# A change to a kernel

A Trainium2 kernel in raw Bass. Each change is traced through the code before it is run; then its result is given, and at the end why.

## The inputs

From the reference program:

~~~python
D_MODEL = 1024
BATCH = 1
SEQ = 256
DEPTH = 1
CHUNK = 64
D_MIX = D_MODEL
N_GROUPS = 4
GROUP_W = D_MIX // N_GROUPS
HEAD_DIM = 64
FOX_HEADS = GROUP_W // HEAD_DIM
FOX_DH = HEAD_DIM
Q_BLOCK = 128
FOX_BIAS_INIT = 2.0
GDN_HEADS = GROUP_W // HEAD_DIM
GDN_DK = HEAD_DIM
GDN_DV = HEAD_DIM
GDN_CONV = 4
HG_HEADS = GROUP_W // HEAD_DIM
HG_DK = HEAD_DIM
HG_DV = HEAD_DIM
HG_KW = HG_HEADS * HG_DK
GLA_HEADS = GROUP_W // HEAD_DIM
GLA_DV = HEAD_DIM
GLA_DK = HEAD_DIM // 2
GLA_KW = GLA_HEADS * GLA_DK
GLA_RANK = 16
GLA_NORM = 16.0
LA_BLOCK = 16
D_FF = ((8 * D_MODEL // 3 + 255) // 256) * 256
FFN_CONV = 3
EPS = 1e-6
IN_SIZES = (
    3 * GROUP_W, FOX_HEADS,
    3 * GROUP_W, GDN_HEADS, GDN_HEADS, GROUP_W,
    HG_KW, HG_KW, GROUP_W, GROUP_W,
    2 * GLA_KW, GROUP_W, GLA_RANK, GROUP_W,
)
IN_COLS = sum(IN_SIZES)
DEPTH_2 = 2
N_A_LAYERS = DEPTH_2 // 2
N_B_LAYERS = DEPTH_2 - N_A_LAYERS
CONV_WIDTH = 3
N_HEADS = 8
HEAD_DIM_2 = D_MODEL // (2 * N_HEADS)
def setup_inputs(seed=0):
    out = dict(first_inputs(seed))
    for name, value in second_inputs(seed + 1).items():
        if name != "x":
            out[name + "_2"] = value
    return out
def setup_inputs(seed=0):
    import zlib
    import numpy as np
    out = dict(_drawn_inputs(seed))
    spreads = {}
    factors = {'fox_b_f': 67.952, 'gla_b_gk': 3.324, 'ffn_conv_b': 2.87, 'g_pre_ple_2': 4.64}
    for name, (base, spread) in spreads.items():
        noise = np.random.default_rng([zlib.crc32(name.encode()), seed]).standard_normal(out[name].shape)
        drawn = base * np.exp(spread * noise) if base else spread * noise
        out[name] = jnp.asarray(drawn.astype(out[name].dtype))
    for name, factor in factors.items():
        out[name] = (out[name] * factor).astype(out[name].dtype)
    return out
~~~

## The kernel

This version passes the check below. Parts that the changes do not touch are left out, as marked.

~~~python
import math
from contextlib import ExitStack
import numpy as np
import concourse.bass as bass
from concourse import mybir
F = mybir.dt.float32
R = mybir.dt.float32r
I32 = mybir.dt.int32
ALU = mybir.AluOpType
ACT = mybir.ActivationFunctionType
AX = mybir.AxisListType.X
P = 128
TOK = 256
TT = TOK // P
D = 1024
KC = D // P
BLK = 2048
RING = 3
# ... lines 19 to 29 left out
STEP = {}
N_BLOCKS = 0
for _name, _n in (("mix_in", 15), ("mix_out", 4), ("ffn0", 3 * PAIRS), ("sc_in", 12), ("sc_out", 4),
                  ("ffn1", 3 * PAIRS), ("ple_proj0", 1), ("ple_gate0", 4), ("att", 12), ("att_out", 4), ("ffn2", 3 * PAIRS), ("ple_proj1", 1), ("ple_gate1", 4)):
    STEP[_name] = N_BLOCKS
# ... lines 35 to 44 left out
MASKS = ("e1", "e2", "e4", "e8", "e16", "e32", "e64", "after", "tri", "ones", "tri_again",
# ... lines 46 to 65 left out
T_PARTS = 5
# ... lines 67 to 71 left out
ONCE = {
# ... lines 73 to 75 left out
    "fox_by_act": ("fox_squares", "fox_rstd", "fox_copied"),
    "gdn_by_dve": ("gdn_sums", "gdn_normed"),
    "fox_by_dve": ("fox_sums", "fox_normed"),
    "decay_by_act": ("decay", "decay_t", "mt_ready"),
    "grams": ("decay_logs", "qk_gram", "decay_turned", "m_turned"),
    "bias_by_act": ("bias_rows", "lambda_exps"),
# ... lines 82 to 91 stand in the diff
N_DIST = 384
BIAS_ROWS = 33
def build(nc, weights, small_in, x_in, masks_in, ident_in, channel_in, row_in, w_gk_in, p_in, table_in,
          onehot_in, last_gain_in, out):
    PER_KEY = N_HEADS * N_DIST
    bias_dram = nc.dram_tensor("bias_by_distance", (N_HEADS, N_DIST), F, kind="Internal").ap()
    bias_by_key = nc.dram_tensor("bias_by_key", (P, PER_KEY), F, kind="Internal").ap()
    with ExitStack() as ctx:
        sems = {}
        def sem(name):
            if name not in sems:
                sems[name] = ctx.enter_context(nc.semaphore(name))
            return sems[name]
# ... lines 105 to 122 left out
        ones_r = sb("ones", [P, P], R)
        ones = ones_r[:, :].bitcast(F)
# ... lines 125 to 209 left out
        PS = ctx.enter_context(nc.psum_tensor("PS", [P, 8, 512], F))
        sq4 = xn.rearrange("p t n -> p (t n)").rearrange("p (b n) -> p b n", b=4)
# ... lines 212 to 236 left out
        sum_y = place([P, 512])
# ... lines 238 to 269 left out
        def half_sign(name):
            at = ("even", "minus_even_plus_odd").index(name)
# ... lines 272 to 295 left out
        def rows_of_chunk(c):
            return slice(c * CHUNK, (c + 1) * CHUNK)
# ... lines 298 to 300 left out
        QUARTERS = [slice(HALF * q, HALF * (q + 1)) for q in range(4)]
# ... lines 302 to 314 left out
        hi_ready, lo_ready, block_used = sem("hi_ready"), sem("lo_ready"), sem("block_used")
        bank_summed, x_chunk = sem("bank_summed"), sem("x_chunk")
# ... lines 317 to 321 left out
        def bank_sum(u, i):
            return sum(SUMS_OF_ROW[:u]) + i
        def y_square(q, i):
            return sum(SQUARES_OF_POST[:q]) + i
        def y_sum(q, i=1):
            return sum(SUMS_OF_POST[:q]) + i
# ... lines 328 to 334 left out
        def _(sp):
            sp.dma_start(channel[:, 0:KC], channel_in[:, 0:KC]).then_inc(sem("gains_loaded"), 16)
            for b in range(4):
                sp.dma_start(x[:, 2 * b:2 * b + 2, :], x_in[:, 2 * b:2 * b + 2, :]).then_inc(sem(f"x_loaded{b}"), 16)
                quarter = slice(b * BLK // 4, (b + 1) * BLK // 4)
# ... lines 340 to 343 left out
            for half, done in enumerate((sem("half_loaded"), raw_loaded[2])):
                part = slice(half * BLK // 2, (half + 1) * BLK // 2)
                sp.dma_start(raw[:, 2, part], weights[1][:, part]).then_inc(done, 16)
# ... lines 347 to 351 left out
            def weights_in_pieces(n):
                sp.wait_ge(lo_ready, n - RING + 1)
                for piece in range(3):
                    rows = slice(32 * piece, 32 * piece + 32)
# ... lines 356 to 378 left out
            for b in range(4):
                t, half = divmod(b, 2)
                sp.wait_ge(x_chunk, 7 * KC + b + 1)
                sp.dma_start(out[t * P:(t + 1) * P, half * 512:(half + 1) * 512], by_quarter[:, b, :]).then_inc(sem("stored"), 16)
            sp.wait_ge(sem("stored"), 16 * 4)
        @block.gpsimd
        def _(pool):
            own, count = sem("pool_own"), [0]
            def link(ins):
                count[0] += 1
                ins.then_inc(own, 1)
                pool.wait_ge(own, count[0])
            pool.memset(eps[:, :], EPS).then_inc(once("eps_set")[0], 1)
            pool.memset(ones[:, :], 1.0).then_inc(once("ones_set")[0], 1)
            pool.memset(zeros_r[:, :].bitcast(F), 0.0).then_inc(once("zeros")[0], 1)
            pool.wait_ge(sem("mix_done"), 1)
            link(pool.memset(table, NEG))
# ... lines 396 to 411 left out
        def _(pe):
# ... lines 413 to 417 left out
            def columns(n0, slot, bank, operand, channel_major=True, middle=(), chunks=None):
                block_ready(n0)
                a_hi, a_lo = operand
                for f in range(2):
# ... lines 422 to 424 left out
                    for k in range(KC):
# ... lines 426 to 434 left out
                        else:
                            tok = slice(f * P, (f + 1) * P)
                            at = slice(k * 256, (k + 1) * 256)
# ... lines 438 to 442 left out
                last.then_inc(block_used, 1)
            def wide_columns(n0, slot, bank):
# ... lines 445 to 451 left out
                last.then_inc(block_used, 1)
            def add(o, lhs, rhs, start=False, stop=False):
                return pe.matmul(o, lhs, rhs, start=start, stop=stop, skip_group_check=True)
            def columns_by_chunk(p, n0, banks, operand):
                a_hi, a_lo = operand
                high, low = [(k, 0) for k in range(KC)], [(k, 1) for k in range(KC)]
                order = [chunk for pair in zip(high, low) for chunk in pair]
                if p in LED:
                    order = high[0:4] + low[0:1] + high[4:5] + low[1:4] + high[5:6] + low[4:6] + high[6:7] + low[6:7] + high[7:8] + low[7:8]
                for k, lo in order:
                    pe.wait_ge(lo_chunk if lo else hi_chunk, chunk_at(p, k))
                    for j, bank in enumerate(banks):
# ... lines 464 to 466 left out
                        for f in range(2):
                            at = k * 256 + f * P
                            o = PS[:, bank, f * TOK:(f + 1) * TOK]
                            if lo:
                                last = add(o, w_hi[:, slot, at:at + P], a_lo[:, k, :], False, k == KC - 1)
                                if k == KC - 1 and f == 1:
                                    last.then_inc(block_used, 1)
# ... lines 474 to 476 left out
            def columns_by_part(n0, bank, low_last, middle, chunks=None):
# ... lines 478 to 490 left out
                if low_last:
# ... lines 492 to 494 left out
                    part(w_hi, True, last=True).then_inc(block_used, 1)
                else:
# ... lines 497 to 499 left out
                    part(w_lo, False, last=True).then_inc(block_used, 1)
            def channel_rows(n0, slot, operand, k0, first, final, bank_of=lambda c: c // 2, signal=True, at_chunk=None,
                             order=range(KC), signals=(1, 3, 5)):
                block_ready(n0)
                a_hi, a_lo = operand
                for c in order:
                    if at_chunk:
                        at_chunk(c)
                    o = PS[:, bank_of(c), (c % 2) * TOK:(c % 2 + 1) * TOK]
                    for kk in range(2):
                        at = kk * D + c * P
                        ws_hi, ws_lo = w_hi[:, slot, at:at + P], w_lo[:, slot, at:at + P]
                        add(o, ws_hi, a_hi[:, k0 + kk, :], first and kk == 0 and c % 2 == 0)
                        add(o, ws_hi, a_lo[:, k0 + kk, :])
                        last = add(o, ws_lo, a_hi[:, k0 + kk, :], False, final and kk == 1)
                    if final and signal and c in signals:
                        last.then_inc(bank_summed, 1)
                last.then_inc(block_used, 1)
            def last_rows(n, operand, q, k0=6):
# ... lines 519 to 525 stand in the diff
            def mean_of_x(p, bank, total, by_token=False):
                if p == 0:
                    pe.wait_ge(*once("zeros"))
                pe.wait_ge(sem("x_sum"), p + 1)
                last = add(PS[:, bank, 0:TOK], ones[:, :], total[:, 0:TOK], True, True)
                if by_token:
                    for t in range(TT):
                        last = add(PS[:, bank, TOK + 2 * t:TOK + 2 * t + 2], total[:, t * P:(t + 1) * P], ones[:, 0:2], False, True)
                last.then_inc(sem("x_ms"), 1)
            def mean_of_rounded(p, bank):
                pe.wait_ge(sem("x_sum"), p + 1)
                add(PS[:, bank, 0:TOK], ones_r[:, :], sum_hi[:, :], True)
                add(PS[:, bank, 0:TOK], ones_r[:, :], sum_lo[:, :], False, True).then_inc(sem("x_ms"), 1)
            def mean_of_y(q):
                o = PS[:, 7, 0:TOK]
                pe.wait_ge(sem("y_sum"), y_sum(q))
                if q in (1, 4):
# ... lines 543 to 552 stand in the diff
                o = PS[:, 7, 0:TOK]
                chunk = lambda c: sq4[:, c // 2, (c % 2) * TOK:(c % 2 + 1) * TOK]
                for c in range(KC):
                    if c < 6:
                        pe.wait_ge(sem("y_squares"), y_square(q, c // 2 + 1))
                    else:
                        pe.wait_ge(sem("last_y_squares"), c - 5)
                    last = add(o, ones[:, :], chunk(c), c == 0, c == KC - 1)
                last.then_inc(sem("y_ms"), 1)
            def last_layer(p, q):
                def token_major(slot, operand, k0, b, bank, first, final, high=True, low=True):
                    t, half = divmod(b, 2)
                    tok = slice(t * P, (t + 1) * P)
                    o = PS[:, bank, :]
                    for kk in range(2):
                        at = slice(kk * D + half * 512, kk * D + (half + 1) * 512)
                        hi, lo = (a[:, k0 + kk, tok] for a in operand)
# ... lines 570 to 575 left out
                n = STEP["ple_proj1"]
# ... lines 577 to 583 left out
                last.then_inc(block_used, 1)
                n = STEP["ple_gate1"]
                gate = lambda j, b: token_major((n + j) % RING, operand_of(p + 1), 2 * j, b, b, j == 0, j == 3)
                for j in range(2):
# ... lines 588 to 594 left out
                    last.then_inc(block_used, 1)
                def mean_by_token():
                    pe.wait_ge(sem("x_sum"), p + 2)
                    pe.wait_ge(sem("proj_copied"), 2)
                    for t in range(TT):
                        last = add(PS[:, 4, 2 * t:2 * t + 2], sum_x[:, t * P:(t + 1) * P], ones[:, 0:2], t == 0, True)
                    last.then_inc(sem("x_ms"), 1)
                def turn_x(b):
                    t, half = divmod(b, 2)
                    for c in range(4):
                        last = pe.transpose(PS[:, 4 + b, c * P:(c + 1) * P], x[:, 4 * half + c, t * P:(t + 1) * P], ident[:, :])
# ... lines 606 to 616 left out
                gate(3, 0).then_inc(bank_summed, 1)
                gate(3, 1).then_inc(bank_summed, 1)
# ... lines 619 to 624 left out
                gate(3, 2).then_inc(bank_summed, 1)
                gate(2, 3)
                gate(3, 3).then_inc(bank_summed, 1)
# ... lines 628 to 643 left out
            def first_columns():
                def small_products(k):
                    if k == 0:
                        block_ready(0)
                    at = slice(k * SMALL, (k + 1) * SMALL)
# ... lines 649 to 652 left out
                    if k == KC - 1:
                        last.then_inc(block_used, 1)
                for k in range(KC):
                    if k % 2 == 0 and k < 6:
                        pe.wait_ge(sem("quarter_lo"), k // 2 + 1)
                    for lo in range(2):
# ... lines 659 to 662 left out
                        for f in range(2):
                            at = slice(k * 256 + f * P, k * 256 + (f + 1) * P)
# ... lines 665 to 673 left out
                last.then_inc(block_used, 1)
# ... lines 675 to 687 left out
            def project(n, f, ks=range(KC)):
# ... lines 689 to 696 left out
                tok = slice(f * P, (f + 1) * P)
                for k in ks:
# ... lines 699 to 707 left out
                    else:
                        at = slice(k * 256, (k + 1) * 256)
# ... lines 710 to 713 left out
                if f == 1 and ks[-1] == KC - 1:
                    last.then_inc(block_used, 1)
# ... lines 716 to 782 left out
            def gdn_xcx(lv):
# ... lines 784 to 789 left out
                for u in range(8):
                    for even, odd in (QUARTERS[0:2], QUARTERS[2:4]):
                        mm(block_at(0, u, even), y_gd[odd, u, :], inv_t[odd, u, :])
                        last = mm(block_at(0, u, odd), ident[odd, odd], inv_t[odd, u, :])
# ... lines 794 to 809 left out
            def gdn_state_in(c):
                t, half = divmod(c, 2)
# ... lines 812 to 823 left out
            def gdn_state_out(c):
                t, half = divmod(c, 2)
# ... lines 826 to 1029 left out
            def ffn(f, p):
# ... lines 1031 to 1035 left out
                def triple(n, at, pairs_done, odd):
# ... lines 1037 to 1041 left out
                    channel_rows(n + 2, slot(at + 2), hid[odd], 0, False, False)
# ... lines 1043 to 1048 left out
                channel_rows(n0 + 6, slot(6), hid[0], 0, True, False)
# ... lines 1050 to 1053 left out
                channel_rows(n0 + 31, slot(31), hid[1], 0, False, False)
# ... lines 1055 to 1057 left out
                else:
                    channel_rows(n0 + 32, slot(32), hid[0], 0, False, True)
            ffn(0, 1)
            n0 = STEP["sc_in"]
# ... lines 1062 to 1083 left out
            for j in range(4):
                n = STEP["sc_out"] + j
# ... lines 1086 to 1090 left out
                if j < 3:
                    channel_rows(n, n % RING, (act_hi, act_lo), 2 * j, j == 0, False)
            last_rows(n, (act_hi, act_lo), 0)
            mean_of_y(0)
            def ffn_and_ple(layer, p, q):
# ... lines 1096 to 1105 left out
                n = STEP[f"ple_proj{layer}"]
                channel_rows(n, n % RING, (p_hi, p_lo), 0, True, True, lambda c: 4 + c // 2, False, mean_and_last_chunks)
# ... lines 1108 to 1110 left out
                for j in range(4):
                    n = STEP[f"ple_gate{layer}"] + j
                    pe.wait_ge(hi_chunk, chunk_at(p + 1, 2 * j + 1))
                    pe.wait_ge(lo_chunk, chunk_at(p + 1, 2 * j + 1))
                    channel_rows(n, n % RING, (h_hi, h_lo), 2 * j, j == 0, j == 3, at_chunk=y_read if j == 0 else None)
# ... lines 1116 to 1121 left out
            def logits(h):
# ... lines 1123 to 1125 left out
                for m in range(2):
                    r = slice(64 * m, 64 * m + 64)
# ... lines 1128 to 1160 left out
            n0 = STEP["att"]
# ... lines 1162 to 1190 left out
            for j, hook in enumerate((first_out, second_out, None, None)):
                n = STEP["att_out"] + j
# ... lines 1193 to 1195 left out
                if j < 3:
                    channel_rows(n, n % RING, (h_hi, h_lo), 2 * j, j == 0, False, at_chunk=hook)
# ... lines 1198 to 1201 left out
        def _(act):
            own, count = sem("act_own"), [0]
            def mark(ins):
                count[0] += 1
                ins.then_inc(own, 1)
            def link(ins):
                mark(ins)
                act.wait_ge(own, count[0])
            def split(n, slot, lap, steady=True):
                act.wait_ge(raw_loaded[slot], 16 * lap)
                if steady:
                    act.wait_ge(block_used, n - (RING - 1))
# ... lines 1214 to 1217 left out
            def prepare(p, splits_between=()):
                hi = operand_of(p)[0]
                for b in range(4):
# ... lines 1221 to 1224 left out
                    act.activation(sq4[:, b, :], flat(x[:, 2 * b:2 * b + 2, :]), ACT.Square).then_inc(sem("x_squares"), 1)
                    for n in splits_between[b:b + 1]:
                        ahead(n)
            def prepare_led(p):
# ... lines 1229 to 1232 left out
                def square(b, updates):
                    act.wait_ge(x_chunk, row + updates)
                    act.activation(sq4[:, b, :], flat(x[:, 2 * b:2 * b + 2, :]), ACT.Square).then_inc(sem("x_squares"), 1)
# ... lines 1236 to 1238 left out
                square(1, 4)
                square(0, 5)
                high(5, 6)
                square(2, 6)
                high(6, 7)
                high(7, 8)
                square(3, 8)
            def first_chunks():
                for b in range(4):
# ... lines 1248 to 1250 left out
                    quarter = slice(b * BLK // 4, (b + 1) * BLK // 4)
# ... lines 1252 to 1258 left out
                    act.activation(sq4[:, b, :], flat(x[:, 2 * b:2 * b + 2, :]), ACT.Square).then_inc(sem("x_squares"), 1)
# ... lines 1260 to 1263 left out
            def rstd_x(p, bank, dst, squared=None):
# ... lines 1265 to 1269 left out
                    mark(act.activation(part, PS[:, bank, at:at + n], ACT.Ln, scale=1.0 / D, bias=eps[:, :]))
                    at += n
                act.wait_ge(own, count[0])
                if squared is not None:
                    mark(act.activation(squared, dst, ACT.Exp, scale=-1.0))
                    act.wait_ge(own, count[0])
                for part in parts:
                    ins = act.activation(part, part, ACT.Exp, scale=-0.5)
                ins.then_inc(sem("x_rstd"), 1)
# ... lines 1279 to 1287 stand in the diff
                act.activation(first_x, x[:, 0, :], ACT.Identity, scale=ch(PREP[p]))
                act.activation(second_x, x[:, 1, :], ACT.Identity, scale=ch(PREP[p], 1))
                act.activation(first_gain, ch("post", KC * q), ACT.Identity, scale=ch(PREP[p]))
                act.activation(second_gain, ch("post", KC * q + 1), ACT.Identity, scale=ch(PREP[p], 1))
            def rstd_y(q):
                act.wait_ge(sem("y_ms"), q + 1)
                link(act.activation(r_y, PS[:, 7, 0:TOK], ACT.Ln, scale=1.0 / D, bias=eps[:, :]))
# ... lines 1295 to 1307 left out
            def tokens_from(n):
                act.wait_ge(block_used, n + 1)
# ... lines 1310 to 1321 left out
            def gates():
# ... lines 1323 to 1329 left out
                link(act.activation(gate_l, gate_z, ACT.Abs))
                link(act.activation(gate_l, gate_l, ACT.Exp, scale=-1.0))
# ... lines 1332 to 1334 left out
            def gate_exps():
# ... lines 1336 to 1338 left out
                for hh in range(2):
                    a = slice(64 * hh, 64 * hh + 64)
# ... lines 1341 to 1346 left out
            def log_sigmoid(dst, k):
                s = sq[:, (k - 1) * 512:(k - 1) * 512 + dst.shape[1] * dst.shape[2]].rearrange("p (t n) -> p t n", t=TT)
                link(act.activation(s, dst, ACT.Abs))
                link(act.activation(s, s, ACT.Exp, scale=-1.0))
# ... lines 1351 to 1363 left out
            def gdn_squares():
                act.wait_ge(sem("gdn_token_major"), 1)
                act.wait_ge(sem("gk_read"), 1)
                act.activation(sq, PS[:, 0:2, :].rearrange("p b n -> p (b n)"), ACT.Square).then_inc(once("gdn_squares")[0], 1)
            def rstd16(ready, done, scale, n=16):
                act.wait_ge(*once(ready))
                s = stat[:, 8:8 + n]
                link(act.activation(s, s, ACT.Ln, scale=scale, bias=eps[:, :]))
                act.activation(s, s, ACT.Exp, scale=-0.5).then_inc(once(done)[0], 1)
# ... lines 1373 to 1400 left out
            def heads_squares(k):
                if k == 0:
                    act.wait_ge(sem("group_out"), 2)
                    act.activation(sq.rearrange("p (t n) -> p t n", t=TT), xn[:, :, 0:2 * GROUP], ACT.Square) \
                        .then_inc(sem("group_squares"), 1)
                else:
                    act.wait_ge(sem("la_out"), 1)
                    act.activation(sq, PS[:, 6:8, :].rearrange("p b n -> p (b n)"), ACT.Square) \
                        .then_inc(sem("group_squares"), 1)
            def heads_rstd(k):
                act.wait_ge(sem("group_sums"), k + 1)
                s = stat[:, 8:24]
                link(act.activation(s, s, ACT.Ln, scale=1.0 / DH, bias=eps[:, :]))
# ... lines 1414 to 1420 left out
            def fox_squares():
                projected(act, "fox_q")
                projected(act, "fox_k")
                act.activation(sq.rearrange("p (t s n) -> p t s n", t=TT, s=2), tokm[:, :, 0:2, :], ACT.Square) \
# ... lines 1425 to 1550 left out
            def ffn(f, p):
                n0 = STEP[f"ffn{f}"]
# ... lines 1553 to 1555 left out
                def last_tap(dst, src, q, half, ready):
                    for c in range(2):
                        col = q * 2 + (half * FT + c)
# ... lines 1559 to 1562 left out
                def low_part(bank, n_used, copied):
                    act.wait_ge(block_used, n_used)
# ... lines 1565 to 1575 left out
                def hid_part(q, odd):
                    act.wait_ge(sem("hidden_ready"), q + (PAIRS * f + 1))
                    act.activation(hid[odd][0], hidden, ACT.Copy).then_inc(sem("hidden_hi"), 1)
                def triple(q, n_base, step, i, odd):
# ... lines 1580 to 1586 left out
                    hid_part(q, odd)
# ... lines 1588 to 1616 left out
            n0 = STEP["sc_in"]
            def low_part(bank, n_used, copied):
                act.wait_ge(block_used, n_used)
# ... lines 1620 to 1640 left out
                    ahead(n + 2)
                if i:
                    low_part(SC_BANKS[i][2], n + 3, WIDE + 3 * i)
                act.wait_ge(sem("sc_gated"), i + 1)
                act.activation(act_hi[:, 2 * i:2 * i + 2, :], hidden, ACT.Copy).then_inc(sem("sc_hi"), 1)
            for j in range(4):
                ahead(STEP["sc_out"] + j)
            act.wait_ge(*once("bias_by_head"))
            act.activation(bias_row, PS[0:N_HEADS, 5, 0:N_DIST], ACT.Copy).then_inc(once("bias_rows")[0], 1)
            squares_of_y(2, 0, STEP["sc_out"] + 4)
            first_operand(3, 0)
            rstd_y(0)
            prepare_led(3)
            def ffn_and_ple(layer, p, q):
                ffn(1 + layer, p)
                squares_of_y(p, q, STEP[f"ffn{1 + layer}"] + 3 * PAIRS)
                rstd_y(q)
                n = STEP[f"ple_gate{layer}"]
                prepare(p + 1, (n - 1, n))
                act.wait_ge(block_used, n)
# ... lines 1661 to 1691 left out
            def last_products(q):
                z = (s_gate, hidden, y_gate, y_up)
                def gate_sigmoid(b):
                    act.wait_ge(bank_summed, bank_sum(7, b + 1))
                    at = TOK + 2 * (b // 2)
                    act.activation(flat(z[b]), PS[:, b, :], ACT.Sigmoid, scale=r_x[:, at:at + 1]).then_inc(sem("gate_sigmoid"), 1)
                def square(b):
                    act.wait_ge(sem("ple_product"), 5 + b + 1)
                    act.activation(sq4[:, b, :], by_quarter[:, b, :], ACT.Square, accum_out=sum_of_squares[:, b:b + 1]) \
                        .then_inc(sem("y_squares"), 1)
                def rstd(t):
                    act.wait_ge(sem("y_squares"), y_square(q, 2 * t + 2))
                    act.wait_ge(sem("y_sum"), y_sum(q, t + 1))
                    r = norm_r[:, t:t + 1]
                    link(act.activation(r, sum_of_squares[:, 2 * t + 1:2 * t + 2], ACT.Ln, scale=1.0 / D, bias=norm_bias[:, t:t + 1]))
# ... lines 1707 to 1710 left out
                square(0)
                square(1)
                gate_sigmoid(2)
                square(2)
# ... lines 1715 to 1717 left out
                square(3)
                rstd(1)
            def product_squares(b):
                act.wait_ge(sem("ple_product"), b + 1)
                act.activation(sq4[:, b, :], flat(prod[:, 2 * b:2 * b + 2, :]), ACT.Square).then_inc(sem("y_squares"), 1)
            ffn_and_ple(0, 3, 1)
            prepare_led(5)
            a0 = STEP["att"]
# ... lines 1726 to 1742 left out
            def values(j):
                idx = ATT_ORDER.index(("v", j))
                act.wait_ge(block_used, a0 + idx + 1)
# ... lines 1746 to 1749 left out
            def head_squares(j):
                act.wait_ge(sem("heads_out"), j + 1)
                act.activation(head_sq[:, j % 2, 0, :], PS[:, (2, 2, 5, 4)[j], :], ACT.Square)
                act.activation(sq4[:, j, :], PS[:, (2, 2, 5, 4)[j], :], ACT.Square).then_inc(sem("head_squares"), 1)
            def head_rstd(j):
                act.wait_ge(sem("head_ms"), j + 1)
                s = sq4[:, j, :]
                link(act.activation(s, PS[:, (3, 3, 6, 7)[j], :], ACT.Ln, scale=1.0 / P, bias=eps[:, :]))
                act.activation(s, s, ACT.Exp, scale=-0.5).then_inc(sem("head_rstd"), 1)
            def head_hi(j):
                if j == 0:
                    act.wait_ge(block_used, a0 + 9)
# ... lines 1762 to 1804 left out
            ahead(a0 + 12)
            copy_weights(7)
            head_rstd(2)
            ahead(a0 + 13)
            head_hi(2)
            head_squares(3)
            head_rstd(3)
            head_hi(3)
            ahead(a0 + 14)
            ahead(a0 + 15)
            squares_of_y(5, 3, STEP["att_out"] + 4)
            first_operand(6, 3)
            rstd_y(3)
            prepare_led(6)
            ffn_and_ple(1, 6, 4)
        @block.vector
        def _(dve):
            own, count = sem("dve_own"), [0]
            def mark(ins):
                count[0] += 1
                ins.then_inc(own, 1)
            def settle():
                dve.wait_ge(own, count[0])
            def link(ins):
                mark(ins)
                settle()
# ... lines 1831 to 1846 left out
            def sum_of_x(p, dst):
                dve.wait_ge(sem("x_squares"), 4 * p + 2)
                link(tt(dst, sq4[:, 0, :], sq4[:, 1, :], ALU.add))
                dve.wait_ge(sem("x_squares"), 4 * p + 3)
                link(tt(dst, dst, sq4[:, 2, :], ALU.add))
                dve.wait_ge(sem("x_squares"), 4 * p + 4)
                mark(tt(dst, dst, sq4[:, 3, :], ALU.add))
# ... lines 1854 to 1856 left out
            def fold_rounded(dst):
# ... lines 1858 to 1860 left out
                link(tt(near, near, far, ALU.add))
# ... lines 1862 to 1867 left out
            for b in range(4):
                quarter = slice(b * BLK // 4, (b + 1) * BLK // 4)
# ... lines 1870 to 1890 left out
            dve.wait_ge(block_used, 1)
            tt(small_t, PS[0:SMALL, 7, 0:TOK], r_1[0:SMALL, :], ALU.mult).then_inc(sem("proj_bank_read0"), 1)
            def sigmoid_rest(v):
                link(ts(v, v, 1.0, None, ALU.add))
# ... lines 1895 to 1924 left out
            def gk_logs():
# ... lines 1926 to 1928 left out
                link(stt(la[:, :, 2, :], la[:, :, 2, :], 0.0, s, ALU.min, ALU.subtract))
# ... lines 1930 to 1934 left out
            def gdn_scale(s, n):
                dve.wait_ge(block_used, n + 1)
# ... lines 1937 to 1949 left out
            def hg_queries():
                n = BLOCK_OF["hg_q"]
                dve.wait_ge(block_used, n + 1)
                tt(chm[:, 6:8, :], pair(bank_of_block(n)), units(r_1, 2), ALU.mult).then_inc(sem(f"proj_bank_read{n % 2}"), 1)
            def gla_queries_and_keys():
                n = BLOCK_OF["gla_qk"]
                dve.wait_ge(block_used, n + 1)
# ... lines 1957 to 1962 left out
            def gdn_norms():
                dve.wait_ge(*once("gdn_rstd"))
                link(ts(stat[:, 8:16], stat[:, 8:16], DH ** -0.5, None, ALU.mult))
# ... lines 1966 to 1992 left out
            def gdn_first_inverse():
# ... lines 1994 to 1998 left out
                link(tt(inv, units(block_mask("eye"), 8), inv, ALU.subtract))
                tt(inv, inv, inv_t, ALU.subtract).then_inc(sem("inv_ready"), 1)
            def gdn_first_turned():
# ... lines 2002 to 2009 left out
                link(tt(inv_t, units(block_mask("eye"), 8), inv_t, ALU.subtract))
# ... lines 2011 to 2014 left out
            def gdn_xcx(lv):
# ... lines 2016 to 2022 left out
                mark(ts(inv_full[:, :, 0:HALF], inv_t, half_sign("even"), None, ALU.mult))
# ... lines 2024 to 2029 left out
            def gdn_state_in(c):
                t, half = divmod(c, 2)
                r = slice(64 * half, 64 * half + 64)
# ... lines 2033 to 2035 left out
                for hh in range(2):
                    us = slice(t * 4 + hh, t * 4 + hh + 3, 2)
# ... lines 2038 to 2040 left out
            def gdn_state_out(c):
                t, half = divmod(c, 2)
                dve.wait_ge(sem("chunk_done"), c + 1)
                for r in range(2):
                    s = state[:, r, :]
                    ins = stt(s, s, e_last[:, t, half, r:r + 1], PS[:, 2, r * DH:(r + 1) * DH], ALU.mult, ALU.add)
# ... lines 2047 to 2052 left out
            def fox_and_gdn_norm():
# ... lines 2054 to 2056 left out
                link(tt(v, v, s, ALU.mult))
# ... lines 2058 to 2140 left out
            def la_all():
                three = lambda v, b: v.rearrange("p (m two n) -> p m two n", two=2, n=b)
# ... lines 2143 to 2147 left out
                def operand(lv):
# ... lines 2149 to 2152 left out
                    w, z = three(w_lv[:, lv % 4, :], b), three(z_lv[:, lv % 2, :], b)
                    if lv >= 2:
                        dve.wait_ge(sem("pairs"), lv)
                    mark(tt(z[:, :, 0, :], w[:, :, 0, :], three(k3, b)[:, :, 0, :], ALU.mult))
                    tt(z[:, :, 1, :], w[:, :, 1, :], three(q3, b)[:, :, 1, :], ALU.mult).then_inc(sem("level_operand"), 1)
# ... lines 2158 to 2169 left out
                operand(0)
                for lv in range(8):
                    if lv < 7:
                        operand(lv + 1)
# ... lines 2174 to 2187 left out
            def half_lo(n, half):
                dve.wait_ge(hi_ready, n + 1)
                part = slice(half * BLK // 2, (half + 1) * BLK // 2)
                ins = tt(w_lo[:, n % RING, part], raw[:, n % RING, part], w_hi[:, n % RING, part].bitcast(F), ALU.subtract)
                if half:
# ... lines 2193 to 2262 left out
            def chunk_done(u, c, n_used):
                if c < 6:
                    dve.wait_ge(bank_summed, bank_sum(u, c // 2 + 1))
                else:
                    dve.wait_ge(block_used, n_used)
            def add_residual(u, n_used):
                def update(c):
                    chunk_done(u, c, n_used)
# ... lines 2271 to 2277 left out
                ahead(n_used - 1)
# ... lines 2279 to 2287 left out
            def add_post(u, q, y, banks_first=False, between=None):
                scaled, done = sem("y_scaled"), [T_PARTS * q]
                dve.wait_ge(sem("y_rstd"), q + 1)
                def scale(b, half=None):
                    if half is None:
                        tt(y_scaled[b], y(b), units(r_y, 2), ALU.mult).then_inc(scaled, 1)
                    else:
                        tt(y_scaled[b][:, half, :], y(b)[:, half, :], r_y, ALU.mult).then_inc(scaled, 1)
# ... lines 2296 to 2343 left out
            def led_chunks(u, q, y, scale, update):
# ... lines 2345 to 2374 left out
                scale(3)
                lo(4)
                update(6)
                lo(5)
                update(7)
                lo(6)
# ... lines 2381 to 2395 stand in the diff
                link(tt(total, total, sq4[:, 3, 0:TOK], ALU.add))
                dve.wait_ge(sem("y_squares"), y_square(q, 4))
                link(tt(bank_2, sq4[:, 2, 0:TOK], sq4[:, 2, TOK:512], ALU.add))
                link(tt(total, total, bank_2, ALU.add))
                dve.wait_ge(sem("y_squares"), y_square(q, 5))
                tt(total, total, sq4[:, 3, TOK:512], ALU.add).then_inc(done, 1)
            add_residual(0, STEP["mix_out"] + 4)
# ... lines 2403 to 2411 left out
            def ffn(f, p):
                n0 = STEP[f"ffn{f}"]
# ... lines 2414 to 2416 left out
                def read(z, bank, done, q, n_used):
                    dve.wait_ge(block_used, n_used)
                    tt(z, pair(bank), units(r_x[:, 0:TOK], 2), ALU.mult).then_inc(done, 1)
                    dve.wait_ge(done, q + (PAIRS * f + 1))
                def read_wide(z, bank, done, q, n_used, copied):
                    dve.wait_ge(block_used, n_used)
# ... lines 2423 to 2425 left out
                    tt(z, z, units(r_x[:, 0:TOK], 2), ALU.mult).then_inc(done, 1)
                    dve.wait_ge(done, q + (PAIRS * f + 1))
# ... lines 2428 to 2438 left out
                def hid_part(q, odd):
                    dve.wait_ge(sem("hidden_hi"), q + (PAIRS * f + 1))
                    tt(hid[odd][1], hidden, hid[odd][0].bitcast(F), ALU.subtract).then_inc(sem("hidden_split"), 1)
                def triple(q, n_base, step, i, odd):
# ... lines 2443 to 2449 left out
                    hid_part(q, odd)
# ... lines 2451 to 2482 left out
            add_residual(1, STEP["ffn0"] + 3 * PAIRS)
            n0 = STEP["sc_in"]
            def add_parts(z, bank, n_used, copied):
                dve.wait_ge(block_used, n_used)
# ... lines 2487 to 2489 left out
            for i in range(4):
                n = n0 + 3 * i
                ahead(n)
                if i == 0:
# ... lines 2494 to 2496 left out
                    dve.wait_ge(block_used, n + 1)
                    tt(s_gate, pair(SC_BANKS[0][0]), units(r_x2, 2), ALU.mult).then_inc(sem("sc_gc"), 1)
                    dve.wait_ge(sem("sc_gc"), 1)
                    dve.wait_ge(block_used, n + 2)
# ... lines 2501 to 2518 left out
                dve.wait_ge(block_used, n + 3)
                if i == 0:
                    link(tt(z_gate, pair(SC_BANKS[0][2]), units(r_x[:, 0:TOK], 2), ALU.mult))
                else:
                    add_parts(z_gate, SC_BANKS[i][2], n + 3, WIDE + 3 * i)
                    link(tt(z_gate, z_gate, units(r_x[:, 0:TOK], 2), ALU.mult))
# ... lines 2525 to 2528 left out
            for j in range(4):
                ahead(STEP["sc_out"] + j)
            sum_of_y(0)
            add_post(2, 0, pair)
            def ffn_and_ple(layer, p, q):
                ffn(1 + layer, p)
                n = STEP[f"ple_gate{layer}"]
# ... lines 2536 to 2546 left out
                def read(b, half=None):
                    c = 2 * b + 1 if half is None else 2 * b + half
                    chunk_done(row, c, n + 4)
                    if half is None:
                        ins = tt(z[b], pair(b), units(r_x[:, 0:TOK], 2), ALU.mult)
                    else:
                        ins = tt(z[b][:, half, :], pair(b)[:, half, :], r_x[:, 0:TOK], ALU.mult)
                    ins.then_inc(sem("ple_z"), 1)
                def product(b, half=None):
                    dve.wait_ge(sem("gate_sigmoid"), 5 * layer + (b + 1 if half is None else b + half + 1))
                    if half is None:
                        ins = tt(prod[:, 2 * b:2 * b + 2, :], z[b], pair(4 + b), ALU.mult)
                    else:
                        ins = tt(prod[:, 6 + half, :], z[b][:, half, :], proj_67[:, half * TOK:(half + 1) * TOK], ALU.mult)
# ... lines 2561 to 2565 left out
                def last_square(half):
                    dve.wait_ge(sem("ple_product"), 4 + half)
                    v = prod[:, 6 + half, :]
                    tt(sq4[:, 3, half * TOK:(half + 1) * TOK], v, v, ALU.mult).then_inc(sem("last_y_squares"), 1)
                slot = (n + 5) % RING
                dve.wait_ge(raw_loaded[slot], 16 * ((n + 5) // RING + 1))
                dve.wait_ge(block_used, n + 5 - (RING - 1))
# ... lines 2573 to 2587 left out
            def last_products(z, q):
# ... lines 2589 to 2595 left out
                def bias(t):
                    dve.wait_ge(sem("y_squares"), y_square(q, 2 * t + 1))
                    ts(norm_bias[:, t:t + 1], sum_of_squares[:, 2 * t:2 * t + 1], 1.0 / D, EPS, ALU.mult, ALU.add) \
                        .then_inc(sem("y_sum"), 1)
# ... lines 2600 to 2621 left out
            ahead(STEP["att"])
# ... lines 2623 to 2627 left out
            def lambda_sums():
                lv4 = rows("lambda", 256).rearrange("p (a b d) -> p a b d", a=2, b=2)
                lj = lg1[0].rearrange("p a n -> p (a n)")[:, 0:P].rearrange("p (a d) -> p a d", a=2)
                link(tt(lj, lv4[:, :, 0, :], lv4[:, :, 1, :], ALU.mult))
                dve.tensor_reduce(lam[:, 0:2], lj, AX, ALU.add).then_inc(sem("lambda_sums"), 1)
            def lambda_minus():
                dve.wait_ge(*once("lambda_exps"))
                link(tt(lam[:, 2:3], lam[:, 1:2], lam[:, 0:1], ALU.subtract))
                link(ts(lam[:, 3:4], lam[:, 2:3], -LAMBDA_INIT, None, ALU.add))
            a0 = STEP["att"]
            def keys(j):
                idx = ATT_ORDER.index(("k", j))
                dve.wait_ge(block_used, a0 + idx + 1)
                tt(k_t[:, 2 * j:2 * j + 2, :], pair(ATT_BANK[idx]), units(r_x[:, 0:TOK], 2), ALU.mult).then_inc(sem("kq_read"), 1)
            def queries(j):
                idx = ATT_ORDER.index(("q", j))
                dve.wait_ge(block_used, a0 + idx + 1)
# ... lines 2645 to 2673 left out
            def head_norm(j):
                dve.wait_ge(sem("head_rstd"), j + 1)
                stt(q_t[:, 2 * j:2 * j + 2, :], pair((2, 2, 5, 4)[j]), 1.0 - LAMBDA_INIT,
                    sq4[:, j, :].rearrange("p (c n) -> p c n", c=2), ALU.mult, ALU.mult).then_inc(sem("heads_normed"), 1)
# ... lines 2678 to 2853 left out
~~~

## The check

Each version is built for the chip and then run in the instruction-level simulator with its race detector on. The run must end, and the outputs must be finite and agree with the reference within bounds. A version can fail by a data race, a semaphore race, a deadlock, NaN or inf, wrong values, a read of memory that it has not written, or a refusal by the build. The simulator fills memory that was never written with NaN and refuses most reads of bytes that still belong to an earlier tile. The race detector takes semaphore waits and drains, with what follows from them, as order. Queue order serves between TensorE's matmuls and transposes, except in the row-tile case below; on another engine it does not order a compute instruction's write after an earlier compute instruction's read, whatever the distance. It also counts as data races, when nothing orders them, two engines on one PSUM bank and 32-partition quadrant, reads included; two matmuls from different row tiles of one tiling mode into one bank and quadrant; and two Pool instructions in which different Q7 cores both read or both write the same 16 partitions, the cores being counted from each operand's start partition. A wait on an engine's compute instruction covers its earlier compute instructions. Most reads of SBUF or PSUM bytes last written under another tensor's name are refused, padding included.

## Change 1, to the kernel above

~~~diff
--- before.py
+++ after.py
@@ -82,10 +82,10 @@
     "bias_by_pe": ("bias_by_head",),
     "constants": ("eps_set", "ones_set", "zeros"),
 }
-SUMS_OF_ROW = [3, 3, 4, 4, 3, 4, 4, 4]
+SUMS_OF_ROW = [3, 3, 5, 4, 3, 5, 4, 4]
 LED = (3, 5, 6)
 SIX_FIRST = (6, 0, 1, 2, 3, 4, 5, 7)
-SQUARES_OF_POST = [5, 5, 3, 5, 5, 5]
+SQUARES_OF_POST = [6, 5, 3, 6, 5, 5]
 SUMS_OF_POST = [2, 1, 0, 2, 1, 2]
 N_HEADS = 8
 LAMBDA_INIT = 0.8 - 0.6 * math.exp(-0.3)
@@ -519,7 +519,8 @@
                 def seven(c):
                     if c == 7:
                         pe.wait_ge(sem("y_squares"), y_square(q, 1))
-                channel_rows(n, n % RING, operand, k0, False, True, at_chunk=seven, order=SIX_FIRST, signals=(6, 1, 3, 5))
+                channel_rows(n, n % RING, operand, k0, False, True, at_chunk=seven, order=SIX_FIRST,
+                             signals=(6, 1, 3, 4, 5) if q in (0, 3) else (6, 1, 3, 5))
             def keep_busy(n, bank):
                 for _ in range(n):
                     add(PS[:, bank, :], zeros_r[:, 0:P], zeros_r[:, :], True, True)
@@ -543,10 +544,10 @@
                     add(o, ones[:, :], sum_y[:, 0:TOK], True, True).then_inc(sem("y_ms"), 1)
                     return
                 add(o, ones[:, :], sum_y[:, 0:TOK], True)
-                pe.wait_ge(sem("y_squares"), y_square(q, 5))
-                add(o, ones[:, :], sq4[:, 3, TOK:512])
                 pe.wait_ge(sem("y_sum"), y_sum(q, 2))
-                add(o, ones[:, :], sum_y[:, TOK:512], False, True).then_inc(sem("y_ms"), 1)
+                add(o, ones[:, :], sum_y[:, TOK:512])
+                pe.wait_ge(sem("y_squares"), y_square(q, 6))
+                add(o, ones[:, :], sq4[:, 3, TOK:512], False, True).then_inc(sem("y_ms"), 1)
                 keep_busy(8, 4)
             def mean_of_products(q):
                 pe.wait_ge(sem("x_rstd"), 5)
@@ -1279,9 +1280,13 @@
             def squares_of_y(u, q, n_used):
                 act.wait_ge(bank_summed, bank_sum(u, 1))
                 act.activation(sq4[:, 3, 0:TOK], PS[:, 3, 0:TOK], ACT.Square).then_inc(sem("y_squares"), 1)
-                for b in range(3):
+                for b in range(2 if q in (0, 3) else 3):
                     act.wait_ge(bank_summed, bank_sum(u, b + 2))
                     act.activation(sq4[:, b, :], PS[:, b, :], ACT.Square).then_inc(sem("y_squares"), 1)
+                for half in range(2 if q in (0, 3) else 0):
+                    act.wait_ge(bank_summed, bank_sum(u, half + 4))
+                    at = slice(half * TOK, (half + 1) * TOK)
+                    act.activation(sq4[:, 2, at], PS[:, 2, at], ACT.Square).then_inc(sem("y_squares"), 1)
                 act.wait_ge(block_used, n_used)
                 act.activation(sq4[:, 3, TOK:512], PS[:, 3, TOK:512], ACT.Square).then_inc(sem("y_squares"), 1)
             def first_operand(p, q):
@@ -2381,15 +2386,17 @@
                 lo(7)
             def sum_of_y(q):
                 done = sem("y_sum")
+                total, bank_2 = sum_y[:, 0:TOK], sum_y[:, TOK:512]
                 if q in (0, 3):
+                    dve.wait_ge(sem("y_squares"), y_square(q, 2))
+                    link(tt(total, sq4[:, 0, 0:TOK], sq4[:, 0, TOK:512], ALU.add))
+                    mark(tt(total, total, sq4[:, 3, 0:TOK], ALU.add))
                     dve.wait_ge(sem("y_squares"), y_square(q, 3))
-                    link(tt(sum_y, sq4[:, 0, :], sq4[:, 1, :], ALU.add))
-                    link(tt(sum_y[:, 0:TOK], sum_y[:, 0:TOK], sum_y[:, TOK:512], ALU.add))
-                    tt(sum_y[:, 0:TOK], sum_y[:, 0:TOK], sq4[:, 3, 0:TOK], ALU.add).then_inc(done, 1)
-                    dve.wait_ge(sem("y_squares"), y_square(q, 4))
-                    tt(sum_y[:, TOK:512], sq4[:, 2, 0:TOK], sq4[:, 2, TOK:512], ALU.add).then_inc(done, 1)
+                    link(tt(bank_2, sq4[:, 1, 0:TOK], sq4[:, 1, TOK:512], ALU.add))
+                    tt(total, total, bank_2, ALU.add).then_inc(done, 1)
+                    dve.wait_ge(sem("y_squares"), y_square(q, 5))
+                    tt(bank_2, sq4[:, 2, 0:TOK], sq4[:, 2, TOK:512], ALU.add).then_inc(done, 1)
                     return
-                total, bank_2 = sum_y[:, 0:TOK], sum_y[:, TOK:512]
                 dve.wait_ge(sem("y_squares"), y_square(q, 3))
                 link(tt(sum_y, sq4[:, 0, :], sq4[:, 1, :], ALU.add))
                 link(tt(total, total, bank_2, ALU.add))
~~~

### Trace

1. The diff, hunk by hunk.
 - Constants: `SUMS_OF_ROW[2]` and `[5]` go 4 to 5 (semaphore `bank_summed`). `SQUARES_OF_POST[0]` and `[3]` go 5 to 6 (`y_squares`).
 - `last_rows`: for q in (0, 3), `signals` becomes `(6, 1, 3, 4, 5)`. This touches `bank_summed` and PSUM banks 0 to 3.
 - `mean_of_y`: the last two adds into bank 7 swap, as do their waits on `y_sum` 2 and `y_squares` 6.
 - `squares_of_y`: for q in (0, 3), bank 2 is squared in two halves into `sq4[:, 2, ...]`.
 - `sum_of_y`: for q in (0, 3), the adds are rearranged over `total` and `bank_2`, the two halves of `sum_y`.

2. Do the counts of `bank_summed` agree? `bank_sum(2, i)` is 3+3+i = 6+i, and `bank_sum(5, i)` is 3+3+5+4+3+i = 18+i. With `order=SIX_FIRST`, the chunks run 6, 0, 1, 2, 3, 4, 5, 7. The test `if final and signal and c in signals` therefore raises the semaphore after chunk 6 (7), chunk 1 (8), chunk 3 (9), chunk 4 (10) and chunk 5 (11). That is five increments in row 2, and row 5 gives 19 to 23 the same way. The last row starts at 27, up by two with the two added increments. Calls with q = 1 and 4 keep four signals, matching rows 3 and 6. The counts close.

3. Do the counts of `y_squares` agree? For q = 0, ACT posts chunk 6 (1), bank 0 (2), bank 1 (3), bank 2 low half (4), bank 2 high half (5) and chunk 7 (6). For q = 3 the base is 6+5+3 = 14, so the values run 15 to 20. `range(2 if q in (0, 3) else 3)` and the added loop of two give exactly six. `SQUARES_OF_POST` says 6, so this closes.

4. Which accesses touch bank 2 during the new half squares? In `channel_rows`, `o = PS[:, bank_of(c), (c % 2) * TOK:(c % 2 + 1) * TOK]` puts chunk 4 at bank 2, columns 0:256, and chunk 5 at bank 2, columns 256:512. Both outputs cover all 128 partitions. ACT does `act.wait_ge(bank_summed, bank_sum(u, half + 4))`. For u = 2, half = 0 this is 10, which the last matmul of chunk 4 posts. ACT then reads `PS[:, 2, 0:256]`.
 After chunk 4, PE goes on to chunk 5, six matmuls into the same bank 2. The question is whether anything holds PE there until ACT has read. The hook is `seven(c)`, which waits only under `if c == 7`, on `y_square(q, 1)`. At c = 5 it does nothing, and `channel_rows` has no other wait inside its loop; `block_ready(n0)` came before chunk 6.

5. Could ACT instead be held until chunk 5 ends? Its waits before the low-half read are 7, 8, 9 and 10 of `bank_summed`. Chunk 5 posts 11, and `block_used` reaches `n_used` only after chunk 7. ACT waits for both of those later. So neither direction is ordered. The Trainium skill's PSUM page says two engines on one bank and quadrant collide even at disjoint columns, with reads included, and the check counts the pair as a race. Different columns do not help. This is a data race at `sc_out`, and again at `att_out` with q = 3 (wait value 22).

6. Contrast with the other squares. Chunk 6 in bank 3 is read after value 7, and chunk 7 writes bank 3 only after `y_square(q, 1)`, so that pair is ordered. Bank 0 is read after chunk 1 and bank 1 after chunk 3, and no later chunk of this block writes either. The high half of bank 2 waits for 11, after chunk 5, and chunk 7 goes to bank 3. Only the low half of bank 2 is exposed.

7. `sum_of_y` for q = 0. DVE waits for `y_squares` 2, which covers `sq4[:, 3, 0:TOK]` (1) and `sq4[:, 0, :]` (2). `link` settles the first add into `total`, and the second is marked. After value 3, `link(tt(bank_2, sq4[:, 1, ...]))` waits for the whole own count, so the marked add is covered too. Then `tt(total, total, bank_2, ALU.add).then_inc(done, 1)` reads `bank_2`, with no settle.

8. Next comes `dve.wait_ge(sem("y_squares"), y_square(q, 5))`, then `tt(bank_2, sq4[:, 2, 0:TOK], sq4[:, 2, TOK:512], ALU.add)`, which writes `bank_2`. Does the wait order that write after the read in step 7? Value 5 comes from ACT's high-half square, which depends on `bank_summed` alone and not on `y_sum`. DVE never waits on `done` here, and the read instruction does not raise `own`. The check says that on a non-TensorE engine the queue does not order a write after an earlier read. A second data race stands, on SBUF `sum_y[:, TOK:512]`. The removed code had linked its only earlier read of that half before overwriting it.

9. `mean_of_y`. PE waits for `y_sum` 1 and adds `sum_y[:, 0:TOK]` with start True. It then waits for `y_sum` 2, adds `sum_y[:, TOK:512]`, waits for `y_squares` 6 and adds `sq4[:, 3, TOK:512]` with stop, posting `y_ms`. The terms are chunks 0, 1, 6, 2 and 3 in `total`, 4 and 5 in `bank_2`, and 7 directly. All eight appear once. DVE writes `bank_2` after posting `y_sum` 1, but PE's first add reads only `total`, so those are disjoint.

10. Can it stall? PE needs `y_squares` 1 before chunk 7, and ACT supplies it from chunk 6 alone. ACT's wait for `n_used` is met once chunk 7 ends. DVE posts `y_sum` 1 after squares 3 and `y_sum` 2 after squares 5. No cycle appears in the printed lines.

11. Weighing: counts and values hold and no deadlock shows. Two unordered pairs remain, both data races. The first met is PE's chunk 5 write into bank 2 against ACT's read of that bank's low half at `sc_out`. The unlinked overwrite of `bank_2` on DVE follows shortly after. Neither depends on an omitted line, since `channel_rows`, `seven`, `squares_of_y` and the new branch of `sum_of_y` are printed whole. The forecast is a data race.

Verdict before the run: it fails with a data race (chance of passing: 3 in 100).

### Result

The version failed with a data race.

~~~text
PsumBankConflict: PSUM bank conflict (core 0): Activation READ(PS) and the earlier PE WRITE(PS) both use PSUM bank 2, partitions 0-31, and nothing orders them: the earlier instruction is PE instruction #3788 and engine Activation is only synchronized with PE instructions through #3782.
Prior Instruction I-3605 :  PE Matmult out=[dt.float32@PS_set+1280:[[4096, 128], [1, 256]]] in=[dt.float32r@act_hi_52_set+1792:[[2048, 128], [1, 256]], dt.float32r@w_lo_set+3712:[[6144, 128], [1, 128]]] start_tensor_calc=False stop_tensor_calc=True tile_size=(128, 128) tile_position=(0, 0)  update:S[bank_summed]++1
Current Instruction I-7243 : ACT Activation wait:S[bank_summed]>=10 out=[dt.float32@xn_set+1024:[[2048, 128], [1, 256]]] in=[dt.float32@PS_set+1024:[[4096, 128], [1, 256]], 0, 1, 0] func=ActivationFunctionType.Square  update:S[y_squares]++1
~~~

## Trying a fix

Steps 4 and 5 found it: PE #3788 is the last matmul of chunk 5, S[bank_summed]>=10 covers #3782, the end of chunk 4, and the ACT Square reads bank 2. PE needs a wait before chunk 5. Step 8's `bank_2` overwrite is mended too.

~~~diff
--- before.py
+++ after.py
@@ -518,4 +518,6 @@
             def last_rows(n, operand, q, k0=6):
                 def seven(c):
+                    if c == 5 and q in (0, 3):
+                        pe.wait_ge(sem("y_squares"), y_square(q, 4))
                     if c == 7:
                         pe.wait_ge(sem("y_squares"), y_square(q, 1))
@@ -2395,4 +2397,5 @@
                     link(tt(bank_2, sq4[:, 1, 0:TOK], sq4[:, 1, TOK:512], ALU.add))
                     tt(total, total, bank_2, ALU.add).then_inc(done, 1)
+                    dve.wait_ge(done, y_sum(q))
                     dve.wait_ge(sem("y_squares"), y_square(q, 5))
                     tt(bank_2, sq4[:, 2, 0:TOK], sq4[:, 2, TOK:512], ALU.add).then_inc(done, 1)
~~~

`y_squares` 4 is posted by the low-half square, so chunk 5 writes bank 2 only after that read. The square needs `bank_summed` only through chunk 4, so no cycle forms; q = 1 and 4 are excluded, where the fourth square needs chunk 5. Waiting for `y_sum(q)` completes the read of `bank_2` before its overwrite. No count changes. The remaining risk is an omitted user of `sum_y` that relied on the old, later first write. Chance of passing: 88 in 100.

The patched version passed the check.

The passing run reported no conflict at `sc_out` or `att_out`; the patched version was not run on a chip. The patch cures the fault: chunk 5 follows the low-half read. It gives up the overlap of that square with chunk 5's matmuls, but keeps the square ahead of that chunk. The wait on `y_sum(q)` rests on the code: no run tested it alone or reported the overwrite.

## Why change 1 failed

The check counts a TensorE write and a ScalarE read on one PSUM bank and quadrant as a race when nothing orders them, even at disjoint columns. The Trainium skill's PSUM page measures such an overlap as `PSUM_COLLISION` and says that colliding readers mostly get wrong data, so the kernel's results on a chip could be wrong when the two overlap. Before the change, bank 2 was squared whole, after the increment that chunk 5 posts.

The trace in hindsight. The forecast of a data race was right, and steps 4 and 5 decided it. Recounted: 18+4 = 22 for u = 5, base 27 for row 7, and `y_squares` 15 to 20 for q = 3 all hold.

The q = 3 half, and step 2's remark on q = 1 and 4, rest on `last_rows` calls that are left out. The message shows only the `sc_out` pair, since the first fault ended that run; the `att_out` pair was never reported.

Step 8 named a second fault, the unlinked overwrite of `bank_2` on DVE. No message showed it either. The patched version passes with that overwrite held behind `y_sum(q)`, which agrees with step 8 but does not prove it.

To carry over. When a wait is moved earlier so that an engine reads part of a PSUM bank, check whether any other engine's access to that bank and quadrant, at whatever columns, is left ordered neither before nor after the read.
